# A change to a kernel

A Trainium2 kernel in raw Bass. Each change is traced through the code before it is run; then its result is given, and at the end why.

## The inputs

From the reference program:

~~~python
D_MODEL = 1024
BATCH = 1
SEQ = 256
DEPTH = 2
DEC_BATCH = 8
DEC_SEQ = 1
PAST_LEN = 2048
PAGE_SIZE = 128
N_META = 16
NH_M = 4
DH_M = 128
W_M = NH_M * DH_M
MLSTM_CHUNK = 128
C_CONV = 512
CONV_W = 31
H_A = 8
KV_A = 2
DH_A = 64
ROT_DIM = DH_A // 4
ROPE_THETA = 500000.0
WINDOW = 128
ATTN_BLOCK = WINDOW
D_FF = 2816
FFN_CONV_W = 3
IN_SIZES = (W_M, W_M, W_M, NH_M, NH_M, W_M, C_CONV, C_CONV, H_A * DH_A, KV_A * DH_A, KV_A * DH_A, 3 * D_MODEL)
IN_COLS = sum(IN_SIZES)
RMS_EPS = 1e-6
LN_EPS = 1e-5
kernel_name = "hybrid_mlstm_conformer_swa_step"
_drawn_inputs = setup_inputs
def setup_inputs(seed: int = 0) -> dict:
    key = jax.random.key(seed)
    ks = list(jax.random.split(key, 40))
    def nrm(shape, scale):
        return scale * jax.random.normal(ks.pop(), shape, jnp.float32)
    wb = min(WINDOW, PAST_LEN)
    d = {}
    d['x_prompt'] = nrm((BATCH, SEQ, D_MODEL), 1.0)
    d['x_sample'] = nrm((DEC_BATCH, DEC_SEQ, D_MODEL), 1.0)
    d['state_mlstm_c'] = nrm((DEPTH, DEC_BATCH, NH_M, DH_M, DH_M), 0.05)
    d['state_mlstm_n'] = nrm((DEPTH, DEC_BATCH, NH_M, DH_M), 0.1)
    d['state_mlstm_m'] = nrm((DEPTH, DEC_BATCH, NH_M), 1.0)
    d['state_conv'] = nrm((DEPTH, DEC_BATCH, CONV_W - 1, C_CONV), 0.5)
    d['cache_swa_k'] = nrm((DEPTH, DEC_BATCH, wb, KV_A, DH_A), 1.0)
    d['cache_swa_v'] = nrm((DEPTH, DEC_BATCH, wb, KV_A, DH_A), 1.0)
    d['state_ffn_conv'] = nrm((DEPTH, DEC_BATCH, FFN_CONV_W - 1, D_FF), 1.0)
    d['meta_tokens'] = nrm((N_META, D_MODEL), 1.0)
    d['norm1_g'] = 1.0 + nrm((DEPTH, D_MODEL), 0.02)
    d['w_in'] = nrm((DEPTH, D_MODEL, IN_COLS), D_MODEL ** -0.5)
    d['b_igate'] = nrm((DEPTH, NH_M), 0.1)
    d['b_fgate'] = 3.0 + nrm((DEPTH, NH_M), 0.5)
    d['w_mlstm_out'] = nrm((DEPTH, W_M, D_MODEL), W_M ** -0.5)
    d['w_dconv'] = nrm((DEPTH, CONV_W, C_CONV), CONV_W ** -0.5)
    d['b_dconv'] = nrm((DEPTH, C_CONV), 0.02)
    d['ln_conv_g'] = 1.0 + nrm((DEPTH, C_CONV), 0.02)
    d['ln_conv_b'] = nrm((DEPTH, C_CONV), 0.02)
    d['w_conv_out'] = nrm((DEPTH, C_CONV, D_MODEL), C_CONV ** -0.5)
    d['attn_sinks'] = nrm((DEPTH, H_A), 0.5)
    d['w_attn_out'] = nrm((DEPTH, H_A * DH_A, D_MODEL), (H_A * DH_A) ** -0.5)
    d['b_merge'] = nrm((DEPTH, 3 * D_MODEL), 0.02)
    d['w_out'] = nrm((DEPTH, D_MODEL, D_MODEL), D_MODEL ** -0.5)
    d['norm2_g'] = 1.0 + nrm((DEPTH, D_MODEL), 0.02)
    d['w_ffn_gate'] = nrm((DEPTH, D_MODEL, D_FF), D_MODEL ** -0.5)
    d['w_ffn_up'] = nrm((DEPTH, D_MODEL, D_FF), D_MODEL ** -0.5)
    d['w_ffn_conv'] = nrm((DEPTH, FFN_CONV_W, D_FF), FFN_CONV_W ** -0.5)
    d['b_ffn_conv'] = nrm((DEPTH, D_FF), 0.02)
    d['w_ffn_down'] = nrm((DEPTH, D_FF, D_MODEL), D_FF ** -0.5)
    d['final_norm_g'] = 1.0 + nrm((D_MODEL,), 0.02)
    return d
def setup_inputs(seed=0):
    import zlib
    import numpy as np
    out = dict(_drawn_inputs(seed))
    spreads = {}
    factors = {'attn_sinks': 5.553, 'b_merge': 3.838, 'final_norm_g': 2.797}
    for name, (base, spread) in spreads.items():
        noise = np.random.default_rng([zlib.crc32(name.encode()), seed]).standard_normal(out[name].shape)
        drawn = base * np.exp(spread * noise) if base else spread * noise
        out[name] = __import__('jax').numpy.asarray(drawn.astype(out[name].dtype))
    for name, factor in factors.items():
        out[name] = (out[name] * factor).astype(out[name].dtype)
    return out
~~~

## The kernel

This version passes the check below. Parts that the changes do not touch are left out, as marked.

~~~python
from contextlib import ExitStack
import numpy as np
import concourse.bass as bass
from concourse import mybir
F32 = mybir.dt.float32
F32R = mybir.dt.float32r
ALU = mybir.AluOpType
ACT = mybir.ActivationFunctionType
AX = mybir.AxisListType
P = 128
D_MODEL = 1024
SEQ = 256
# ... lines 13 to 18 left out
W_M = NH_M * DH_M
C_CONV = 512
CONV_W = 31
HIST = CONV_W - 1
H_A = 8
KV_A = 2
R_A = H_A // KV_A
DH_A = 64
ROT_DIM = DH_A // 4
ROPE_THETA = 500000.0
# ... lines 29 to 32 left out
LN_EPS = 1e-5
NP = N_META + SEQ
T = NP + NS
KD = D_MODEL // P
KC = C_CONV // P
# ... lines 38 to 69 left out
def constants():
# ... lines 71 to 78 left out
    inv = np.power(np.float32(ROPE_THETA), -np.arange(half, dtype=np.float32) / half).astype(np.float32)
    ang = (pos[None, :] * inv[:, None]).astype(np.float32).astype(np.float64)
# ... lines 81 to 104 left out
def weight_pieces():
    out = []
    def add(kind, i, nk, ncol, tiles, k0=0):
        out.append((kind, i, nk, ncol, tiles, k0))
    for kind, count in (("glub", 4), ("glua", 4), ("ka", 1), ("va", 1), ("qa", 4)):
        for i in range(count):
            add(kind, i, KD, P, [(kind, i)])
    add("if", 0, KD, 8, [("if", 0)])
# ... lines 113 to 119 stand in the diff
        add("out", i, KD, P, [("out", i)])
    for i in range(KF):
# ... lines 122 to 129 left out
PIECES = weight_pieces()
N_PIECES = len(PIECES)
SLOTS = 6
AHEAD = 4
assert N_PIECES % SLOTS == 0
# ... lines 135 to 141 stand in the diff
LAST_RUN = {(kind, t): r for r, (n, kind, t) in enumerate(RUNS)}
FIRST_RUN = {(kind, t): r for r, (n, kind, t) in reversed(list(enumerate(RUNS)))}
TILES = sorted(LAST_RUN, key=lambda k: LAST_RUN[k])
TILE_NO = {k: i for i, k in enumerate(TILES)}
ON_ACT = ("glub", "ka", "va", "qa", "km", "vm", "qm", "o", "g")
ACT_NO, DVE_NO = {}, {}
for _k in TILES:
    _d = ACT_NO if _k[0] in ON_ACT else DVE_NO
    _d[_k] = len(_d)
DMAS = [2 if k[0] in ("qa", "yc") or k[:2] == ("qm", 0) else 1 for k in PIECES]
RAW_THROUGH = []
for _n in range(N_PIECES):
# ... lines 154 to 156 left out
for _kind in ("out", "down"):
    for _t in range(KD):
        _n = RUNS[LAST_RUN[_kind, _t]][0] + (1 if _t < KD - 1 else 0)
# ... lines 160 to 165 stand in the diff
        return nk
# ... lines 167 to 171 left out
MASKS_THROUGH = [1, 2, 4, 6, 8, 10]
# ... lines 173 to 175 left out
def program(nc, ins, outs):
# ... lines 177 to 180 left out
    with ExitStack() as ctx:
# ... lines 182 to 196 left out
        zone = {}
# ... lines 198 to 200 left out
        def at(name, shape, offset_floats, dt=F32):
            size = int(np.prod(shape[1:]))
            assert offset_floats + size <= arena_floats, (name, offset_floats, size)
            zone[name] = (offset_floats, offset_floats + size)
            return nc.alloc_sbuf_tensor_at(name, shape, dt, offset=arena_at + 4 * offset_floats)
        TK = KC * T
        gates = at("gates", [P, 24, T], 0)
# ... lines 208 to 217 left out
        merged = at("merged", [P, KD, T], o)
        u_pad = at("u_pad", [P, KC, HIST + NP], o)
# ... lines 220 to 246 left out
        assert o <= zone["cache_k_rows"][0]
        prod = at("prod", [P, 2, T], zb)
        squares = at("squares", [P, 4, T], zb)
        vd = at("vd", [NS, NS, P], zone["cache_v_rows"][0])
        conv_rows = at("conv_rows", [HIST, C_CONV], zone["scores"][0])
        conv_rows_s = at("conv_rows_s", [NS, C_CONV], zone["scores"][0] + C_CONV)
        kv_rows = at("kv_rows", [P, 4 * P], zone["probs_t"][0])
        o = zone["va_rows"][0]
# ... lines 255 to 257 left out
        km_rows = at("km_rows", [P, 3, W_M], o); o += 3 * W_M
# ... lines 259 to 281 left out
        dw_b = at("dw_b", [P, NH_M, 2 * NS], o); o += 2 * NH_M * NS
        c_prompt = at("c_prompt", [P, NH_M, P], o); o += W_M
        assert o <= zone["cache_k_rows"][0]
        n_rows = at("n_rows", [36, P], zone["km_rows"][0])
        o = zone["o_sig"][0]
        s_keys = at("s_keys", [P, 2 * R_A * NS], o); o += 64
        s_rows = at("s_rows", [64, WINDOW + 8], o); o += WINDOW + 8
        p_keys = at("p_keys", [P, 64], o); o += 64
# ... lines 290 to 292 left out
        gate_buf = at("gate_buf", [P, 4, T], zone["o_sig"][0])
        last_gates = at("last_gates", [P, 10, KF], zone["ml_hi"][0])
        gate_rows = at("gate_rows", [110, 2, P], zone["ml_hi"][0] + 224)
# ... lines 296 to 301 left out
        ps_tile = [ctx.enter_context(nc.psum_tensor(f"ps_tile{i}", [P, 512], F32)) for i in range(3)]
        work = [ctx.enter_context(nc.psum_tensor(f"work{i}", [P, 512], F32)) for i in range(5)]
# ... lines 304 to 310 left out
        def sem(name, per_layer, before=0):
# ... lines 312 to 314 left out
        def value(name, l, k):
            per_layer, before = counts[name]
            return l * per_layer + before + k
# ... lines 318 to 320 left out
        raw_in = [sem(f"raw_in{i}", RAW_THROUGH[N_PIECES - SLOTS + i]) for i in range(SLOTS)]
# ... lines 322 to 334 left out
        runs_done = sem("runs_done", N_RUNS, 6)
# ... lines 336 to 349 left out
        ln_summed = sem("ln_summed", 2)
# ... lines 351 to 364 left out
        w_hi_ready = sem("w_hi_ready", N_PIECES)
# ... lines 366 to 381 left out
        ln_std = sem("ln_std", 1)
# ... lines 383 to 400 left out
        took_dve = sem("took_dve", len(DVE_NO), KD)
# ... lines 402 to 416 left out
        masked = sem("masked", MASKS_THROUGH[-1])
# ... lines 418 to 421 left out
        ln_inv = sem("ln_inv", 5)
# ... lines 423 to 436 left out
        w_split = [sem(f"w_split{i}", SPLIT_THROUGH[N_PIECES - SLOTS + i]) for i in range(SLOTS)]
# ... lines 438 to 478 left out
        def _(sp):
# ... lines 480 to 486 left out
            with nc.sync.Fori(0, DEPTH) as l:
# ... lines 488 to 525 left out
                def load_c(h):
                    if h == 0:
                        sp.wait_ge(att_lo_ready, value("att_lo_ready", l, 3))
                    if h >= 2:
                        sp.compute_val(value("nums_done", l, h - 1))
                        sp.wait_ge(c_stored[h % 2], value(f"c_stored{h % 2}", l, 16 * (h // 2)))
                        sp.wait_ge(nums_done, value("nums_done", l, h - 1))
                    sp.dma_start(c_head[h % 2][:, :, :], state_c[l, :, h].rearrange("b k v -> k b v")).then_inc(c_in[h % 2], 16)
                def store_c(h):
                    sp.wait_ge(c_new, value("c_new", l, 2 * h + 2))
                    sp.dma_start(s_c[l, :, h].rearrange("b k v -> k b v"), c_head[h % 2][:, :, :]).then_inc(c_stored[h % 2], 16)
# ... lines 537 to 551 left out
                def store_c_prompt():
                    sp.wait_ge(c_prompt_ready, value("c_prompt_ready", l, 4))
                    sp.dma_start(p_c[l, 0].rearrange("h k v -> k h v"), c_prompt[:, :, :]).then_inc(stored, 16)
                def store_n():
# ... lines 556 to 565 left out
                def stores_done():
                    sp.compute_val(value("kv_stored", l, 64))
                    sp.compute_val(value("stored", l, 16 * STORES))
                    sp.compute_val(value("runs_done", l, RUNS_THROUGH[N_PIECES - 2 - SLOTS]))
                    sp.wait_ge(conv_stored, value("conv_stored", l, 32))
                    sp.wait_ge(c_stored[0], value("c_stored0", l, 32))
                    sp.wait_ge(c_stored[1], value("c_stored1", l, 32))
# ... lines 573 to 581 stand in the diff
                        move()
                    used = RUNS_THROUGH[n - SLOTS] if n >= SLOTS else RUNS_THROUGH[n - SLOTS + N_PIECES] - N_RUNS
                    sp.wait_ge(runs_done, value("runs_done", l, used))
                    for dst, src in weight_source(l, n):
                        sp.dma_start(dst, src).then_inc(raw_in[n % SLOTS], 16)
# ... lines 587 to 592 left out
        def _(pe):
# ... lines 594 to 596 left out
            for c in range(KD):
                if c >= 4:
                    pe.wait_ge(took_dve, c - 3)
# ... lines 600 to 613 left out
            pe.wait_ge(took_dve, 5)
# ... lines 615 to 617 left out
            with nc.tensor.Fori(0, DEPTH) as l:
# ... lines 619 to 629 left out
                def project(pieces):
                    runs = []
                    for n in pieces:
# ... lines 633 to 636 left out
                        for j, tile in enumerate(tiles):
# ... lines 638 to 641 left out
                            if opens and t >= 3:
# ... lines 643 to 645 left out
                                else:
                                    pe.wait_ge(took_dve, value("took_dve", l, DVE_NO[old] + 1))
# ... lines 648 to 689 left out
                def turn_new_conv():
                    pe.wait_ge(took_dve, value("took_dve", l, DVE_NO["glua", KC - 1] + 1))
# ... lines 692 to 703 left out
                def rotate():
                    pe.wait_ge(hist_ready, value("hist_ready", l, 3))
                    pe.wait_ge(took_act, value("took_act", l, ACT_NO["qa", 3] + 1))
                    for i, bank in enumerate((0, 3, 4, 1, 2)):
                        if bank == 1:
                            pe.wait_ge(keys_ready, value("keys_ready", l, 2))
                        src = qa_t[:, i, :] if i < R_A else ka_t[:, :]
                        mm(work[bank][:, 0:T], con("rot"), src, start=True, stop=True).then_inc(rotated, 1)
                def move_f():
                    pe.wait_ge(took_dve, value("took_dve", l, DVE_NO["if", 0] + 1))
# ... lines 714 to 752 left out
                def score_unit(u):
# ... lines 754 to 763 left out
                def turn_probs(u):
# ... lines 765 to 778 left out
                def values_unit(u):
# ... lines 780 to 791 left out
                def turn_ml(i):
                    t0, n = BLOCKS[i]
                    bk, bv = ((0, 1), (2, 3), (0, 1))[i]
                    if i == 0:
                        pe.wait_ge(took_act, value("took_act", l, ACT_NO["vm", 3] + 1))
                        pe.wait_ge(masked, value("masked", l, MASKS_THROUGH[-1]))
# ... lines 798 to 807 left out
                def turn_a_wt():
                    pe.wait_ge(dw_ready, value("dw_ready", l, 2))
                    pe.wait_ge(att_lo_ready, value("att_lo_ready", l, 3))
                    for i, (t0, n) in enumerate(BLOCKS):
                        for c, row in ((8 * i, a_row), (8 * i + 4, wt_row)):
                            mm(work[4][0:n, c:c + 4], row[:, t0:t0 + n], ident[0:4, 0:4], start=True, stop=True)
                def spread_dw():
                    for h in range(NH_M):
                        m = mm(work[4][:, 32 + 16 * h:48 + 16 * h], con("sel", 4)[:, h * P:(h + 1) * P], cdw_row[:, NP:NP + 2 * NS],
                               start=True, stop=True)
                    m.then_inc(dw_spread, 1)
# ... lines 819 to 827 left out
                def outer(i):
                    h, half = divmod(i, 2)
                    pe.wait_ge(vd_ready, value("vd_ready", l, h + 1))
                    if i == 0:
                        pe.wait_ge(sk_rows_ready, value("sk_rows_ready", l, 2))
                    else:
                        pe.wait_ge(c_new, value("c_new", l, i))
                    mm(work[3][:, 0:512], dk_rows[:, h * P:(h + 1) * P],
                       vd[:, 4 * half:4 * half + 4, :].rearrange("p b v -> p (b v)"), start=True, stop=True).then_inc(outer_done, 1)
                def nums_sample(h):
                    pe.wait_ge(c_new, value("c_new", l, 2 * h + 2))
                    for b in range(NS):
                        m = mm(work[4][:, T + h * NS + b:T + h * NS + b + 1], c_head[h % 2][:, b, :], qm_t[:, h, NP + b:NP + b + 1],
                               start=True, stop=True)
                    m.then_inc(nums_done, 1)
                def score_ml(h):
# ... lines 844 to 852 left out
                def nums_prompt(h):
# ... lines 854 to 861 left out
                    k = [km_rows[0:ns, blk, h * P:(h + 1) * P] for blk, ns, _, _, _ in SOURCES]
# ... lines 863 to 875 left out
                def sum_conv():
# ... lines 877 to 881 left out
                    m.then_inc(ln_summed, 1)
                def sum_conv_squares():
# ... lines 884 to 886 left out
                    m.then_inc(ln_summed, 1)
# ... lines 888 to 894 left out
                def spread_inverse():
                    pe.wait_ge(dots_inv, value("dots_inv", l, 2))
                    pe.wait_ge(ln_std, value("ln_std", l, 1))
# ... lines 898 to 902 left out
                def turn_gates():
                    pe.wait_ge(last_gate_kept, value("last_gate_kept", l, KF))
                    for half in range(2):
                        m = turn(work[1][0:110, half * P:(half + 1) * P],
# ... lines 907 to 968 stand in the diff
            for i, (t0, n) in enumerate(Y_BLOCKS):
# ... lines 970 to 982 left out
            eng.wait_ge(runs_done, value("runs_done", l, LAST_RUN[tile] + 1))
        @block.scalar
        def _(act):
            go = nc.scalar.activation
            def root_mean(w_sum, n, eps, src, dst, signal):
                act.wait_ge(*w_sum)
                go(dst, src, ACT.Sqrt, bias=eps, scale=1.0 / n).then_inc(signal, 1)
            for c in range(KD):
                act.wait_ge(took_dve, c + 1)
# ... lines 992 to 994 left out
            with nc.scalar.Fori(0, DEPTH) as l:
# ... lines 996 to 999 left out
                def norm(k):
                    root_mean((squares_summed, value("squares_summed", l, KD * k)), D_MODEL, RMS_EPS, work[0][:, 0:T], rms[:, :], rms_ready)
# ... lines 1002 to 1009 left out
                def take(tile):
                    kind, t = tile
                    src = ps_tile[TILE_NO[tile] % 3]
                    if kind == "gate":
# ... lines 1014 to 1016 left out
                        go(last_gates[:, :, t], src[:, T - 10:T], ACT.Copy).then_inc(last_gate_kept, 1)
                        go(gate_buf[:, t % 4, :], src[:, 0:T], ACT.Identity, bias=vcol("b_ffn", t),
# ... lines 1019 to 1023 left out
                    src = src[:, 0:T]
                    if kind == "glub":
                        o = go(sig_b[:, t, :], src, ACT.Sigmoid)
# ... lines 1027 to 1037 left out
                def square(kind, t):
                    k = (KD if kind == "down" else 0) + t
                    act.wait_ge(took_dve, value("took_dve", l, DVE_NO[kind, t] + 1))
# ... lines 1041 to 1077 left out
                def take_sample_scores():
                    act.wait_ge(s_scored, value("s_scored", l, 1))
                    go(s_keys[:, 0:32], work[1][:, P:P + 32], ACT.Copy)
                    go(s_keys[:, 32:64], work[2][:, P:P + 32], ACT.Copy).then_inc(s_keys_ready, 1)
                def exp_sample():
                    act.wait_ge(s_max, value("s_max", l, 6))
                    go(s_rows[:, 0:WINDOW + 1], s_rows[:, 0:WINDOW + 1], ACT.Exp, bias=samp_small[:, 1:2],
                       accum_out=samp_small[:, 2:3]).then_inc(s_exp, 1)
                    go(samp_small[:, 3:4], sink_s, ACT.Exp, bias=samp_small[:, 1:2]).then_inc(s_exp, 1)
                def take_sample_probs():
                    act.wait_ge(s_turned, value("s_turned", l, 2))
                    go(p_keys[:, :], work[1][:, P:P + 64], ACT.Copy).then_inc(s_p_ready, 1)
# ... lines 1090 to 1092 left out
                def exp_unit(u):
# ... lines 1094 to 1102 left out
                def take_probs(u):
# ... lines 1104 to 1111 left out
                def block_att_hi(blk):
                    q0, nq = BLOCKS[blk]
                    act.wait_ge(pv_done, value("pv_done", l, 2 * blk + 2))
                    go(att_hi[:, :, q0:q0 + nq], work[4][:, 0:R_A * nq].rearrange("p (j q) -> p j q", j=R_A), ACT.Copy)\
                        .then_inc(att_hi_ready, 1)
# ... lines 1117 to 1124 left out
                def exp_decay(h):
                    act.wait_ge(decay_arg, value("decay_arg", l, 3 * h + 3))
                    go(decay_d[:, 0:416], decay_d[:, 0:416], ACT.Exp, scale=-1.0).then_inc(decay_ready, 1)
                    go(decay_d[0:N_META, 416:432], decay_d[0:N_META, 416:432], ACT.Exp, scale=-1.0).then_inc(decay_ready, 1)
                def take_nums(h):
                    act.wait_ge(num_done, value("num_done", l, h + 1))
                    go(num_all[:, h, 0:NP], work[2][:, 0:NP], ACT.Copy).then_inc(num_ready, 1)
                    go(c_prompt[:, h, :], work[2][:, NP:NP + P], ACT.Copy).then_inc(c_prompt_ready, 1)
                    go(n_all[:, 32 + h:33 + h], work[2][:, NP + P:NP + P + 1], ACT.Copy).then_inc(n_kept, 1)
# ... lines 1134 to 1136 left out
                def silu_conv():
                    for c in range(KC):
                        act.wait_ge(ln_inv, value("ln_inv", l, c + 2))
                        go(uc[:, c, :], uc[:, c, :], ACT.Silu, bias=vcol("ln_b", c)).then_inc(conv_silu, 1)
                    for c in range(KC):
                        act.wait_ge(conv_silu, value("conv_silu", l, c + 1))
                        go(conv_hi[:, c, :], uc[:, c, :], ACT.Copy).then_inc(conv_hi_ready, 1)
# ... lines 1144 to 1158 left out
                def merged_his(n):
                    for kind, t in PIECES[n][4]:
                        act.wait_ge(merged_ready, value("merged_ready", l, KD + t + 1))
                        go(h_hi[:, t, :], merged[:, t, :], ACT.Copy).then_inc(merged_hi_ready, 1)
                def silus(n):
                    for _, t in PIECES[n][4]:
                        act.wait_ge(took_dve, value("took_dve", l, DVE_NO["gate", t] + 1))
                        go(gate_buf[:, t % 4, :], gate_buf[:, t % 4, :], ACT.Silu).then_inc(gate_silu, 1)
                def act_his(n):
                    for _, t in PIECES[n][4]:
                        act.wait_ge(took_dve, value("took_dve", l, DVE_NO["up", t] + 1))
# ... lines 1170 to 1173 left out
                split_hi(0)
                norm(0)
# ... lines 1176 to 1182 stand in the diff
                        if LAST_RUN[tile] < RUNS_THROUGH[n]:
                            take(tile)
                    if n + AHEAD < N_PIECES:
                        split_hi(n + AHEAD)
                    for kind, t in PIECES[n][4]:
# ... lines 1188 to 1235 stand in the diff
                    if kind == "gate":
                        silus(n)
# ... lines 1238 to 1241 left out
            root_mean((squares_summed, value("squares_summed", DEPTH, 0)), D_MODEL, RMS_EPS, work[0][:, 0:T], rms[:, :], rms_ready)
# ... lines 1243 to 1248 left out
        def _(pool):
            tt = nc.gpsimd.tensor_tensor
            with nc.gpsimd.Fori(0, DEPTH) as l:
                def split_lo(n):
                    nk, ncol = PIECES[n][2], PIECES[n][3]
                    if dve_share(nk, ncol) < nk:
                        pool.wait_ge(w_hi_ready, value("w_hi_ready", l, n + 1))
                        r, h, lo = split_views(n, dve_share(nk, ncol), nk)
                        tt(lo, r, h.bitcast(F32), ALU.subtract).then_inc(w_split[n % SLOTS], 1)
                def scale_c(h):
                    pool.wait_ge(c_in[h % 2], value(f"c_in{h % 2}", l, 16 * (h // 2 + 1)))
                    pool.wait_ge(dk_ready, value("dk_ready", l, 1))
                    c = c_head[h % 2][:, :, :]
                    tt(c, c, dw_b[:, h, NS:2 * NS].unsqueeze(2).to_broadcast([P, NS, P]), ALU.mult).then_inc(c_scaled, 1)
                def spread_v(h):
                    if h == 0:
                        pool.wait_ge(sk_rows_ready, value("sk_rows_ready", l, 2))
                    else:
                        pool.wait_ge(outer_done, value("outer_done", l, 2 * h))
                    tt(vd[:, :, :], v_rows_s[:, h * P:(h + 1) * P].unsqueeze(1).to_broadcast([NS, NS, P]),
                       ident[0:NS, 0:NS].unsqueeze(2).to_broadcast([NS, NS, P]), ALU.mult).then_inc(vd_ready, 1)
# ... lines 1270 to 1272 left out
                        tt(num_all[:, h, :], num_all[:, h, :], o_sig[:, h, :], ALU.mult).then_inc(num_gated, 1)
# ... lines 1274 to 1286 stand in the diff
            tt, ts, stt = nc.vector.tensor_tensor, nc.vector.tensor_scalar, nc.vector.scalar_tensor_tensor
            dve.wait_ge(const_in, 16)
            for c in range(KD):
                dve.wait_ge(x_turned, c + 1)
                dve.tensor_copy(x[:, c, :], work[c % 4][:, 0:T]).then_inc(took_dve, 1)
            dve.wait_ge(tables_in, 16)
            def inverse_root(w):
                dve.wait_ge(rms_ready, w)
                dve.reciprocal(rms_inv[:, :], rms[:, :]).then_inc(rms_inv_ready, 1)
            with nc.vector.Fori(0, DEPTH) as l:
                def split_lo(n):
                    nk, ncol = PIECES[n][2], PIECES[n][3]
                    dve.wait_ge(w_hi_ready, value("w_hi_ready", l, n + 1))
                    r, h, lo = split_views(n, 0, dve_share(nk, ncol))
                    tt(lo, r, h.bitcast(F32), ALU.subtract).then_inc(w_split[n % SLOTS], 1)
                def norm(k):
                    inverse_root(value("rms_ready", l, k + 1))
                    if k == 0:
                        split_lo(1)
                        split_lo(2)
# ... lines 1307 to 1318 left out
                def take(tile):
                    kind, t = tile
                    if tile not in DVE_NO:
                        return
                    bank = ps_tile[TILE_NO[tile] % 3]
                    src = bank[:, 0:T]
                    tile_ready(dve, l, tile)
                    if kind == "glua":
                        dve.wait_ge(took_act, value("took_act", l, ACT_NO["glub", t] + 1))
                        tt(u_pad[:, t, HIST:HIST + NP], src[:, 0:NP], sig_b[:, t, 0:NP], ALU.mult)
                        o = tt(u_new[:, t, :], src[:, NP:T], sig_b[:, t, NP:T], ALU.mult)
# ... lines 1330 to 1344 stand in the diff
                        buf = gate_buf[:, t % 4, :]
# ... lines 1346 to 1348 left out
                        stt(buf[:, 1:NP], src[:, 0:NP - 1], vcol("w_ffn", KF + t), buf[:, 1:NP], ALU.mult, ALU.add).then_inc(gate_conv, 1)
# ... lines 1350 to 1352 left out
                        o = stt(buf[:, 2:NP], src[:, 0:NP - 2], vcol("w_ffn", t), buf[:, 2:NP], ALU.mult, ALU.add)
                    elif kind == "up":
# ... lines 1355 to 1361 stand in the diff
                    for i in range(first, min(first + count, KC * CONV_W)):
                        tap, c = divmod(i, KC)
                        w, dst, src = vcol("w_dconv", i), uc[:, c, 0:NP], u_pad[:, c, tap:tap + NP]
                        if tap == 0:
                            if c == 0:
                                dve.wait_ge(took_dve, value("took_dve", l, DVE_NO["glua", KC - 1] + 1))
                                dve.wait_ge(pad_zero, value("pad_zero", l, 1))
                            ts(dst, src, w, vcol("b_dconv", c), ALU.mult, ALU.add).then_inc(tap_done, 1)
                        else:
                            dve.wait_ge(tap_done, value("tap_done", l, i - KC + 1))
                            stt(dst, src, w, dst, ALU.mult, ALU.add).then_inc(tap_done, 1)
# ... lines 1373 to 1424 left out
                def softmax_sample_1():
# ... lines 1426 to 1437 left out
                def softmax_sample_2():
# ... lines 1439 to 1442 left out
                    dve.reciprocal(sm[:, 5:6], sm[:, 4:5]).then_inc(s_max, 1)
# ... lines 1444 to 1447 left out
                def output_sample():
                    dve.wait_ge(s_pv_done, value("s_pv_done", l, 1))
                    tt(att_s[:, :, :], work[1][:, P + 64:P + 96].rearrange("p (j b) -> p j b", j=R_A),
                       va_t[:, NP:T].unsqueeze(1).to_broadcast([P, R_A, NS]), ALU.mult).then_inc(s_out, 1)
# ... lines 1452 to 1457 stand in the diff
                    blk, g, q0, nq, k0, nk, per_bank = units_of(u)
# ... lines 1459 to 1466 left out
                    for bank in range(R_A // per_bank):
                        c = bank * per_bank * nk
                        stt(scores[0:nq, u % 2, c:c + per_bank * nk].rearrange("p (j k) -> p j k", j=per_bank),
                            work[bank][0:nq, 0:per_bank * nk].rearrange("p (j k) -> p j k", j=per_bank), DH_A ** -0.5,
                            mask.unsqueeze(1).to_broadcast([nq, per_bank, nk]), ALU.mult, ALU.add).then_inc(masked, 1)
                    dve.wait_ge(masked, value("masked", l, MASKS_THROUGH[u]))
# ... lines 1473 to 1480 left out
                def softmax_unit_2(u):
# ... lines 1482 to 1486 left out
                    dve.reciprocal(sm[0:nq, 8:12], sm[0:nq, 8:12]).then_inc(unit_p, 1)
# ... lines 1488 to 1490 left out
                def block_att_lo(blk):
                    q0, nq = BLOCKS[blk]
                    dve.wait_ge(att_hi_ready, value("att_hi_ready", l, blk + 2))
                    tt(att_lo[:, :, q0:q0 + nq], work[4][:, 0:R_A * nq].rearrange("p (j q) -> p j q", j=R_A),
                       att_hi[:, :, q0:q0 + nq].bitcast(F32), ALU.subtract).then_inc(att_lo_ready, 1)
# ... lines 1496 to 1499 left out
                def km_weighted(i):
# ... lines 1501 to 1503 left out
                    tt(km_rows[0:n, i, :].rearrange("p (h d) -> p h d", h=NH_M),
# ... lines 1505 to 1517 left out
                def decay_args(h):
                    dve.wait_ge(ml_scored, value("ml_scored", l, h + 1))
                    if h >= 1:
                        dve.wait_ge(dots_done, value("dots_done", l, h))
                    for blk, ns, t0, nt, c in SOURCES:
                        stt(decay_d[0:ns, c:c + nt], work[0][0:ns, t0:t0 + nt], a_wt[0:ns, blk, h:h + 1], con("pmask", ns)[:, 0:nt],
                            ALU.subtract, ALU.add).then_inc(decay_arg, 1)
                def decayed_scores(h):
                    dve.wait_ge(decay_ready, value("decay_ready", l, 2 * h + 2))
                    tt(decay_d[:, 0:416], decay_d[:, 0:416], work[1][:, 0:416], ALU.mult).then_inc(ml_p_ready, 1)
                    tt(decay_d[0:N_META, 416:432], decay_d[0:N_META, 416:432], work[1][0:N_META, 416:432], ALU.mult)\
                        .then_inc(ml_p_ready, 1)
                def add_outer(i):
                    h, half = divmod(i, 2)
                    dve.wait_ge(outer_done, value("outer_done", l, i + 1))
                    dve.wait_ge(c_scaled, value("c_scaled", l, h + 1))
                    c = c_head[h % 2][:, 4 * half:4 * half + 4, :].rearrange("p b v -> p (b v)")
                    tt(c, c, work[3][:, :], ALU.add).then_inc(c_new, 1)
                def centre():
                    dve.wait_ge(ln_summed, value("ln_summed", l, 1))
                    for c in range(KC):
                        stt(uc[:, c, :], work[0][:, 0:T], -1.0 / C_CONV, uc[:, c, :], ALU.mult, ALU.add).then_inc(centred, 1)
                def norm_conv():
                    inv = u_pad[:, 1, 0:T]
                    dve.wait_ge(ln_std, value("ln_std", l, 1))
                    dve.reciprocal(inv, u_pad[:, 0, 0:T]).then_inc(ln_inv, 1)
                    dve.wait_ge(ln_inv, value("ln_inv", l, 1))
                    for c in range(KC):
                        stt(uc[:, c, :], uc[:, c, :], vcol("ln_g", c), inv, ALU.mult, ALU.mult).then_inc(ln_inv, 1)
                def conv_los():
# ... lines 1548 to 1550 left out
                def invert_dots():
# ... lines 1552 to 1554 left out
                    dve.reciprocal(km_t[:, 2, :], km_t[:, 2, :]).then_inc(dots_inv, 1)
# ... lines 1556 to 1563 left out
                def merged_los(n):
                    for kind, t in PIECES[n][4]:
                        dve.wait_ge(merged_hi_ready, value("merged_hi_ready", l, t + 1))
                        tt(h_lo[:, t, :], merged[:, t, :], h_hi[:, t, :].bitcast(F32), ALU.subtract).then_inc(merged_lo_ready, 1)
# ... lines 1568 to 1571 left out
                split_lo(0)
                norm(0)
                split_lo(3)
# ... lines 1575 to 1631 stand in the diff
                        taps((n - CONV_FROM) * TAPS_A_STEP, TAPS_A_STEP)
# ... lines 1633 to 1640 left out
OUTPUTS = [(1, SEQ, D_MODEL), (NS, 1, D_MODEL)] + [
    shape for b, prompt in ((1, True), (NS, False)) for shape in (
        (DEPTH, b, NH_M, DH_M, DH_M), (DEPTH, b, NH_M, DH_M), (DEPTH, b, NH_M), (DEPTH, b, HIST, C_CONV),
# ... lines 1644 to 1653 left out
        ins.append(nc.dram_tensor(name, a.shape, F32, kind="ExternalInput").ap())
# ... lines 1655 to 1659 left out
~~~

## The check

Each version is built for the chip and then run in the instruction-level simulator with its race detector on. The run must end, and the outputs must be finite and agree with the reference within bounds. A version can fail by a data race, a semaphore race, a deadlock, NaN or inf, wrong values, a read of memory that it has not written, or a refusal by the build. The simulator fills memory that was never written with NaN and refuses most reads of bytes that still belong to an earlier tile. The race detector takes semaphore waits and drains, with what follows from them, as order. Queue order serves between TensorE's matmuls and transposes, except in the row-tile case below; on another engine it does not order a compute instruction's write after an earlier compute instruction's read, whatever the distance. It also counts as data races, when nothing orders them, two engines on one PSUM bank and 32-partition quadrant, reads included; two matmuls from different row tiles of one tiling mode into one bank and quadrant; and two Pool instructions in which different Q7 cores both read or both write the same 16 partitions, the cores being counted from each operand's start partition. A wait on an engine's compute instruction covers its earlier compute instructions. Most reads of SBUF or PSUM bytes last written under another tensor's name are refused, padding included.

## Change 1, to the kernel above

~~~diff
--- before.py
+++ after.py
@@ -113,7 +113,7 @@
     for kind, count in (("km", 4), ("vm", 4), ("qm", 4), ("o", 4), ("g", 24)):
         for i in range(count):
             add(kind, i, KD, P, [(kind, i)])
-    for kind in ("yb", "yc", "ya"):
+    for kind in ("yc", "yb", "ya"):
         for i in range(4):
             add(kind, i, KC, 2 * P, [(kind, 2 * i), (kind, 2 * i + 1)])
     for i in range(KD):
@@ -135,7 +135,6 @@
 W_COLS = {"glub": GLU_B, "glua": GLU_A, "ka": K_A, "va": K_A + P, "if": IF_G, "km": K_M, "vm": V_M, "qm": Q_M,
           "o": O_G, "g": G_PRE}
 STEP = {(p[0], p[1]): n for n, p in reversed(list(enumerate(PIECES)))}
-STAGE = [(n - 1) // 2 if n < 14 and n % 2 else n // 2 if n >= 14 and n % 2 == 0 else -1 for n in range(N_PIECES)]
 RUNS = [(n, kind, t) for n, p in enumerate(PIECES) for kind, t in p[4]]
 N_RUNS = len(RUNS)
 RUNS_THROUGH = [sum(1 for r in RUNS if r[0] <= n) for n in range(N_PIECES)]
@@ -160,6 +159,12 @@
         SUM_AFTER.setdefault(max(_n, STEP["out", 3]), []).append((_kind, _t))
 UNITS = [(blk, g) for blk in range(3) for g in range(2)]
 CONV_FROM, TAPS_A_STEP = 8, 4
+SCORES_AT = [21 + 2 * u for u in range(6)]
+TURN_AT = [s + 3 for s in SCORES_AT]
+VALUES_AT = [s + 5 for s in SCORES_AT]
+ML_AT = [43 + 2 * h for h in range(4)]
+OUTER_AT = [44, 45, 46, 47, 50, 51, 52, 53]
+NUMS_AT = [OUTER_AT[2 * h + 1] + 1 for h in range(4)]
 POOL_K = 4
 def dve_share(nk, ncol):
     if ncol == 8:
@@ -573,9 +578,9 @@
                     sp.wait_ge(kv_stored, value("kv_stored", l, 64))
                     sp.wait_ge(stored, value("stored", l, 16 * STORES))
                 other = {0: [load_vectors], 6: [load_states], 14: [store_conv], 24: [store_kv], 28: [store_m],
-                         42: [lambda: load_c(0), lambda: load_c(1)],
-                         48: [lambda: store_c(0)], 50: [lambda: load_c(2)], 52: [lambda: store_c(1)], 54: [lambda: load_c(3)],
-                         56: [lambda: store_c(2)], 60: [store_c_prompt], 64: [lambda: store_c(3)], 68: [store_n],
+                         43: [lambda: load_c(0), lambda: load_c(1)],
+                         50: [lambda: store_c(0)], 52: [lambda: load_c(2), lambda: store_c(1)], 54: [lambda: load_c(3)],
+                         57: [lambda: store_c(2)], 59: [lambda: store_c(3)], 60: [store_c_prompt], 64: [store_n],
                          90: [shift_windows], 132: [store_ffn], N_PIECES - 2: [stores_done]}
                 for n in range(N_PIECES):
                     for move in other.get(n, ()):
@@ -907,62 +912,63 @@
                                  last_gates[:, 5 * half:5 * half + 5, :].rearrange("p t c -> p (t c)"), ident)
                     m.then_inc(gates_turned, 1)
                 for n in range(N_PIECES):
-                    stage = STAGE[n]
+                    if n in SCORES_AT[1:]:
+                        pe.wait_ge(masked, value("masked", l, MASKS_THROUGH[SCORES_AT.index(n) - 1]))
                     if n in GROUPS:
                         project([n, n + 1, n + 2])
                     elif n - 1 not in GROUPS and n - 2 not in GROUPS:
                         project([n])
                     for kind, t in SUM_AFTER.get(n, ()):
                         sum_squares(t, value("sq_act", l, (KD if kind == "down" else 0) + t + 1))
-                    if stage == 2:
+                    if n == 5:
                         turn_conv_history()
-                    if stage == 3:
+                    if n == 8:
                         turn_new_conv()
+                    if n == 9:
                         turn_keys()
-                    if stage == 6:
+                    if n == 14:
                         rotate()
-                    if stage == 7:
+                    if n == 15:
                         move_f()
-                    if stage == 8:
+                    if n == 16:
                         turn_kv()
                         score_sample()
-                    if stage == 9:
+                    if n == 17:
                         turn_sample_scores()
-                    if stage == 10:
+                    if n == 19:
                         turn_sample_probs()
-                    if stage == 11:
+                    if n == 20:
                         values_sample()
-                    if 13 <= stage < 19:
-                        values_unit(stage - 13)
-                    if 12 <= stage < 18:
-                        turn_probs(stage - 12)
-                    if 11 <= stage < 17:
-                        score_unit(stage - 11)
-                    if stage == 18:
+                    if n in VALUES_AT:
+                        values_unit(VALUES_AT.index(n))
+                    if n in TURN_AT:
+                        turn_probs(TURN_AT.index(n))
+                    if n in SCORES_AT:
+                        score_unit(SCORES_AT.index(n))
+                    if n == 39:
+                        turn_a_wt()
+                        spread_dw()
                         turn_ml(0)
                         turn_ml(1)
-                        turn_a_wt()
-                        spread_dw()
-                    if stage == 19:
+                    if n == 41:
                         turn_ml(2)
                         turn_sample_ml()
-                    if 22 <= stage < 30 and stage % 2 == 0:
-                        nums_sample((stage - 22) // 2)
-                    if 20 <= stage < 28:
-                        outer(stage - 20)
-                    if 21 <= stage < 25:
-                        nums_prompt(stage - 21)
-                    if 20 <= stage < 24:
-                        score_ml(stage - 20)
-                    if stage == 24:
+                    if n in NUMS_AT:
+                        nums_sample(NUMS_AT.index(n))
+                    if n in OUTER_AT:
+                        outer(OUTER_AT.index(n))
+                    if n - 2 in ML_AT:
+                        nums_prompt(ML_AT.index(n - 2))
+                    if n in ML_AT:
+                        score_ml(ML_AT.index(n))
+                    if n == 51:
                         sum_conv()
-                    if stage == 25:
+                    if n == 53:
                         sum_conv_squares()
-                    if stage == 26:
                         spread_m()
-                    if stage == 28:
+                    if n == 55:
                         turn_n()
-                    if stage == 29:
+                    if n == 58:
                         spread_inverse()
                     if n == STEP["down", 1]:
                         turn_gates()
@@ -1176,7 +1182,6 @@
                 split_hi(3)
                 take_ffn_history()
                 for n in range(N_PIECES):
-                    stage = STAGE[n]
                     if n == STEP["gate", 0]:
                         norm(1)
                     for tile in PIECES[n][4]:
@@ -1188,48 +1193,49 @@
                         if kind in ("out", "down") and LAST_RUN[kind, t] < RUNS_THROUGH[n]:
                             square(kind, t)
                     kind = PIECES[n][0]
-                    if stage == 2:
+                    if n == 6:
                         take_history()
-                    if stage == 3:
+                    if n == 9:
                         take_conv_rows()
+                    if n == 10:
                         take_keys()
-                    if stage == 8:
+                    if n == 16:
                         log_forget()
+                        take_sample_scores()
                         take_kv()
-                        take_sample_scores()
+                    if n == 18:
+                        exp_sample()
+                    if n == 19:
+                        take_sample_probs()
+                    if n == 21:
                         weights_ml()
-                    if stage == 9:
-                        exp_sample()
-                    if stage == 10:
-                        take_sample_probs()
-                    if stage == 11:
                         sample_att_hi()
-                    if stage in (14, 16, 18):
-                        block_att_hi((stage - 14) // 2)
-                    if 12 <= stage < 18:
-                        take_probs(stage - 12)
-                    if 11 <= stage < 17:
-                        exp_unit(stage - 11)
-                    if stage == 18:
+                    if n - 1 in SCORES_AT:
+                        exp_unit(SCORES_AT.index(n - 1))
+                    if n in TURN_AT:
+                        take_probs(TURN_AT.index(n))
+                    if n - 1 in VALUES_AT[1::2]:
+                        block_att_hi(VALUES_AT.index(n - 1) // 2)
+                    if n == 40:
                         take_ml_rows(0)
                         take_ml_rows(1)
-                    if stage == 19:
+                    if n == 42:
                         take_ml_rows(2)
                         take_sample_ml()
-                    if 21 <= stage < 25:
-                        take_nums(stage - 21)
-                    if 20 <= stage < 24:
-                        exp_decay(stage - 20)
-                    if stage == 24:
+                    if n - 1 in ML_AT:
+                        exp_decay(ML_AT.index(n - 1))
+                    if n - 3 in ML_AT:
+                        take_nums(ML_AT.index(n - 3))
+                    if n == 52:
                         square_conv()
-                    if stage == 25:
+                    if n == 54:
                         root_mean((ln_summed, value("ln_summed", l, 2)), C_CONV, LN_EPS, work[1][:, 0:T], u_pad[:, 0, 0:T], ln_std)
-                        silu_conv()
-                    if stage == 28:
+                    if n == 56:
                         sample_nums()
                         denominators()
                         take_n()
-                    if stage == 29:
+                        silu_conv()
+                    if n == 60:
                         ml_his()
                     if kind == "ya":
                         merged_his(n)
@@ -1274,13 +1280,12 @@
                 for n in range(AHEAD):
                     split_lo(n)
                 for n in range(N_PIECES):
-                    stage = STAGE[n]
                     if n + AHEAD < N_PIECES:
                         split_lo(n + AHEAD)
-                    if stage in (19, 21, 23, 25):
-                        scale_c((stage - 19) // 2)
-                        spread_v((stage - 19) // 2)
-                    if stage == 28:
+                    if n + 2 in OUTER_AT[0::2]:
+                        scale_c(OUTER_AT.index(n + 2) // 2)
+                        spread_v(OUTER_AT.index(n + 2) // 2)
+                    if n == 57:
                         gate_nums()
         @block.vector
         def _(dve):
@@ -1330,15 +1335,15 @@
                     elif kind == "if":
                         dve.wait_ge(tiny_in, value("tiny_in", l, 16 * 5))
                         o = ts(if_rows[:, :], bank[0:8, 0:T], bias_if, None, ALU.add)
-                    elif kind == "yb":
-                        o = tt(merged[:, t, :], src, gates[:, KD + t, :], ALU.mult)
-                    elif kind in ("yc", "ya"):
-                        u = t if kind == "yc" else KD + t
+                    elif kind == "yc":
+                        o = tt(merged[:, t, :], src, gates[:, 2 * KD + t, :], ALU.mult)
+                    elif kind in ("yb", "ya"):
+                        u = t if kind == "yb" else KD + t
                         if u >= 2:
                             dve.wait_ge(merged_ready, value("merged_ready", l, u - 1))
                         else:
-                            dve.wait_ge(took_dve, value("took_dve", l, DVE_NO["yb", KD - 1] + 1))
-                        o = tt(prod[:, t % 2, :], src, gates[:, (2 * KD if kind == "yc" else 0) + t, :], ALU.mult)
+                            dve.wait_ge(took_dve, value("took_dve", l, DVE_NO["yc", KD - 1] + 1))
+                        o = tt(prod[:, t % 2, :], src, gates[:, (KD if kind == "yb" else 0) + t, :], ALU.mult)
                     elif kind in ("out", "down"):
                         o = tt(x[:, t, :], x[:, t, :], src, ALU.add)
                     elif kind == "gate":
@@ -1355,7 +1360,7 @@
                         dve.wait_ge(gate_silu, value("gate_silu", l, t + 1))
                         o = tt(gate_buf[:, t % 4, :], gate_buf[:, t % 4, :], src, ALU.mult)
                     o.then_inc(took_dve, 1)
-                    if kind in ("yc", "ya"):
+                    if kind in ("yb", "ya"):
                         dve.wait_ge(took_dve, value("took_dve", l, DVE_NO[tile] + 1))
                         tt(merged[:, t, :], merged[:, t, :], prod[:, t % 2, :], ALU.add).then_inc(merged_ready, 1)
                 def taps(first, count):
@@ -1452,6 +1457,7 @@
                     dve.wait_ge(s_out, value("s_out", l, 1))
                     tt(att_s[:, :, :], att_s[:, :, :], work[2][:, 2 * P:2 * P + 32].rearrange("p (j b) -> p j b", j=R_A), ALU.add)\
                         .then_inc(s_out, 1)
+                def sample_att_lo():
                     dve.wait_ge(att_hi_ready, value("att_hi_ready", l, 1))
                     tt(att_lo[:, :, NP:T], att_s[:, :, :], att_hi[:, :, NP:T].bitcast(F32), ALU.subtract).then_inc(s_lo, 1)
                 def softmax_unit_1(u):
@@ -1575,57 +1581,58 @@
                 nc.vector.memset(u_pad[:, :, 0:HIST], 0.0).then_inc(pad_zero, 1)
                 for n in range(N_PIECES):
                     kind = PIECES[n][0]
-                    stage = STAGE[n]
                     if n == STEP["gate", 0]:
                         norm(1)
                     for tile in PIECES[n][4]:
                         if LAST_RUN[tile] < RUNS_THROUGH[n]:
                             take(tile)
-                    if stage == 4:
+                    if n + AHEAD < N_PIECES:
+                        split_lo(n + AHEAD)
+                    if n == 10:
                         conv_sample()
-                    if stage == 6:
+                    if n == 14:
                         rope()
                         self_products()
-                    if stage == 8:
+                    if n == 17:
+                        softmax_sample_1()
+                    if n == 18:
+                        softmax_sample_2()
+                    if n == 19:
                         row_stage()
-                    if stage == 9:
-                        softmax_sample_1()
-                        softmax_sample_2()
-                    if stage == 11:
+                    if n == 20:
                         output_sample()
-                    if 12 <= stage < 18:
-                        softmax_unit_2(stage - 12)
-                    if stage in (14, 16, 18):
-                        block_att_lo((stage - 14) // 2)
-                    if 11 <= stage < 17:
-                        softmax_unit_1(stage - 11)
-                    if stage == 18:
+                    if n - 2 in SCORES_AT:
+                        softmax_unit_2(SCORES_AT.index(n - 2))
+                    if n == 22:
+                        sample_att_lo()
+                    if n - 1 in VALUES_AT[1::2]:
+                        block_att_lo(VALUES_AT.index(n - 1) // 2)
+                    if n in SCORES_AT:
+                        softmax_unit_1(SCORES_AT.index(n))
+                    if n == 39:
                         take_a_wt()
                         sample_dk()
                         km_weighted(0)
                         km_weighted(1)
-                    if stage == 19:
+                    if n == 41:
                         km_weighted(2)
-                    if 20 <= stage < 24:
-                        decay_args(stage - 20)
-                    if 20 <= stage < 28:
-                        add_outer(stage - 20)
-                    if 20 <= stage < 24:
-                        decayed_scores(stage - 20)
-                    if stage == 24:
+                    if n in ML_AT:
+                        decay_args(ML_AT.index(n))
+                    if n in OUTER_AT:
+                        add_outer(OUTER_AT.index(n))
+                    if n - 1 in ML_AT:
+                        decayed_scores(ML_AT.index(n - 1))
+                    if n == 51:
                         centre()
-                    if stage == 25:
+                    if n == 55:
                         norm_conv()
-                    if stage == 26:
+                    if n == 57:
                         conv_los()
-                    if stage == 28:
                         invert_dots()
-                    if stage == 29:
+                    if n == 59:
                         divide_nums()
                     if kind == "ya":
                         merged_los(n)
-                    if n + AHEAD < N_PIECES:
-                        split_lo(n + AHEAD)
                     if kind == "up":
                         act_los(n)
                     if CONV_FROM <= n < CONV_FROM + 31:
~~~

### Trace

1. Hunks in order.
- `weight_pieces`: the y kinds become yc, yb, ya.
- `STAGE` goes; `SCORES_AT`, `TURN_AT`, `VALUES_AT`, `ML_AT`, `OUTER_AT` and `NUMS_AT` come in.
- SP: the `load_c`, `store_c`, `store_c_prompt` and `store_n` moves change pieces (c_head, c_prompt).
- PE: every step gets a piece number, and a `masked` wait comes before `project` at the later score pieces (work banks 0 to 4).
- ACT: the same renumbering; `silu_conv` leaves the `root_mean` piece (54) and runs at 56 (u_pad, uc, work[1]).
- Pool: `scale_c`, `spread_v` and `gate_nums` move (c_head, vd, num_all).
- DVE take: yc now writes `merged` directly; yb and ya go through `prod` (`merged_ready`, `took_dve`).
- DVE: `sample_att_lo` is split out, `split_lo(n + AHEAD)` moves forward, and `norm_conv` goes to piece 55, `conv_los` and `invert_dots` to 57.

2. Piece numbers: glub 0–3, glua 4–7, ka 8, va 9, qa 10–13, if 14, km 15–18, vm 19–22, qm 23–26, o 27–30, g 31–54 (24 pieces). The y pieces begin at 55, four per kind with two tiles each: yc 55–58, yb 59–62, ya 63–66. The old stage 25 was piece 50, stage 26 was 52 and stage 29 was 58.

3. Do the y operands exist in the new order? yc carries attention output. `VALUES_AT` is 26, 28, ..., 36, and `block_att_lo` runs at 29, 33 and 37, well before 55. yb carries the convolution, with `silu_conv` at 56 and `conv_los` at 57, before 59. ya carries the mLSTM, with `ml_his` at 60, before 63. The gate indices agree: yc uses `2 * KD + t`, yb uses `KD + t`, ya uses `t`. This closes.

4. `merged_ready` counts: yb waits from `u = t`, so t=2 waits for 1 and t=7 for 6. ya waits from `u = KD + t`, so t=0 waits for 7 and t=7 for 14. yb tiles 0 and 1 wait for the last yc tile through `DVE_NO["yc", KD - 1] + 1`. `merged_his` still waits for `KD + t + 1`, which counts ya as second. The counts hold.

5. c_head: `outer(i)` at 44..47 and 50..53, `add_outer` at the same pieces. `scale_c`/`spread_v` run at 42, 44, 48, 50, two before 44, 46, 50, 52. `nums_sample` runs at 46, 48, 52, 54. SP's load(2) at 52 waits for `nums_done` 1 and `c_stored0` 16, whose store sits at 50. Could Pool stall in a cycle? Pool at 48 waits in `scale_c(2)` for a load that SP issues at 52. SP reaches 52 after the weights through 51, where loading piece 51 needs `runs_done` through 45. PE reaches 45 using splits through 45, and Pool issued `split_lo(52)` before `scale_c(2)`. `load_c(2)` also needs `nums_done` 1, from PE at 46, and `store_c(1)` at 52 needs `c_new` 4, from DVE at 47. Pool's earlier work covers both.
For `scale_c(3)` at 50: load 3 sits at SP 54, needing `runs_done` through 47 and `nums_done` 2 from PE at 48; Pool is already past `split_lo(54)`. No cycle shows.

6. The moved `norm_conv`: which bytes does it use? Two consecutive layout lines read `merged = at("merged", [P, KD, T], o)` and `u_pad = at("u_pad", [P, KC, HIST + NP], o)`. Neither advances `o` between them, so both start at the same offset. With T = 280 and HIST + NP = 302, `merged[:, 0, :]` is floats 0–279 and `merged[:, 1, :]` is 280–559. `u_pad[:, 0, 0:T]` is floats 0–279 and `u_pad[:, 1, 0:T]` is 302–581. The names alias.

7. Who writes and reads these at 54 and 55? ACT at 54 runs `root_mean((ln_summed, ...), ..., u_pad[:, 0, 0:T], ln_std)`, writing floats 0–279. DVE at 55 first runs `for tile in PIECES[n][4]: ... take(tile)`, and piece 55 is ("yc", 0), ("yc", 1). Each has its only run in that piece, so `LAST_RUN[tile] < RUNS_THROUGH[55]` holds. The take is `tt(merged[:, t, :], src, gates[:, 2 * KD + t, :], ALU.mult)`, writing floats 0–559. Only afterwards does `norm_conv` run `dve.wait_ge(ln_std, value("ln_std", l, 1))` and `dve.reciprocal(inv, u_pad[:, 0, 0:T])`. Before the change, `norm_conv` stood at 50 and the first `merged` write at 55, so the alias was dead by then.

8. Is the ACT write at 54 ordered against the DVE write at 55 by something else? The take passes `tile_ready`, which is `runs_done`. PE's run of the yc tile 0 needs its ps_tile bank free: the tile three earlier is g 21, released by `took_act` at ACT's piece 52. Tile 1 needs g 22, piece 53. Both releases precede `root_mean` at 54. PE's weights for 55 come from `split_hi(55)` at ACT piece 51. DVE at 54 does `split_lo(58)`, which waits for `w_hi_ready` 59; ACT signals that at 54, before `root_mean`. PE's `ln_summed` 2 feeds ACT, and no result of `root_mean` returns to PE before the yc take. Outside `project`, the new PE waits at 54 and 55 are `c_new` and whatever `turn_n` needs. No printed wait carries `ln_std` to DVE before the take. The engines are independent and ordered only by semaphores, as the Trainium skill's architecture page says. The two writes to floats 0–279 are unordered.

9. What follows even on a friendly schedule? If ACT wrote first, `merged[:, 0, :]` overwrites the deviation and `reciprocal` reads bytes last written under `merged`'s name, which the checker refuses; it then writes `inv` over floats 302–581, damaging `merged` tiles 1 and 2's space. If DVE wrote first, ACT spoils yc tile 0. Every schedule loses.

10. The split of `silu_conv` to 56 uses `ln_inv` c + 2 from `norm_conv` at 55: ordered. `sample_att_lo` at 22 waits for `att_hi_ready` 1 from ACT at 21: ordered. The moved `split_lo` keeps its `w_hi_ready` wait.

11. Ranking: the ACT write of `u_pad[:, 0]` against the DVE write of `merged[:, 0]` is unordered on every schedule and is met at the DVE write, one instruction stretch before the foreign-name read in `norm_conv`. The forecast is therefore a data race, with the refused read as the next candidate and wrong values behind it.

Verdict before the run: it fails with a data race (chance of passing: 3 in 100).

### Result

The version failed with a data race.

~~~text
RaceCondition: Single-core race (core 0)
WRITE(merged_64) without proper synchronization with prior op WRITE(u_pad_65) which is Activation instruction #219, but this WRITE is only synchronized with Activation instructions through #218.
Prior Instruction I-6963 : ACT Activation wait:S[ln_summed]>=R[Activation_tmp_6465] out=[dt.float32@u_pad_65_set:[[1208, 128], [1, 280]]] in=[dt.float32@work1_set:[[512, 128], [1, 280]], 0.00001, 0.001953125, 0] func=ActivationFunctionType.Sqrt  update:S[ln_std]++1
Current Instruction I-9656 : DVE TensorTensor wait:S[runs_done]>=R[DVE_tmp_9653] out=[dt.float32@merged_64_set:[[2240, 128], [1, 280]]] in=[dt.float32@ps_tile1_set:[[512, 128], [1, 280]], dt.float32@gates_55_set+4480:[[6720, 128], [1, 280]]] op=AluOpType.mult  update:S[took_dve]++1
~~~

## Trying a fix

Steps 6 and 7 found this fault: prior I-6963, the ACT Sqrt into `u_pad_65`, signals `ln_std`; current I-9656, a DVE TensorTensor into `merged_64`, waits only for `runs_done`, reaching Activation #218. One cure is to end the convolution before yc; later yc writes can also be ordered after the `conv_los` reads, in case `uc` lies under `merged`.

~~~diff
--- before.py
+++ after.py
@@ -1231,9 +1231,9 @@
                     if n == 54:
                         root_mean((ln_summed, value("ln_summed", l, 2)), C_CONV, LN_EPS, work[1][:, 0:T], u_pad[:, 0, 0:T], ln_std)
+                        silu_conv()
                     if n == 56:
                         sample_nums()
                         denominators()
                         take_n()
-                        silu_conv()
                     if n == 60:
                         ml_his()
@@ -1337,4 +1337,5 @@
                         o = ts(if_rows[:, :], bank[0:8, 0:T], bias_if, None, ALU.add)
                     elif kind == "yc":
+                        dve.wait_ge(took_dve, value("took_dve", l, DVE_NO[tile]))
                         o = tt(merged[:, t, :], src, gates[:, 2 * KD + t, :], ALU.mult)
                     elif kind in ("yb", "ya"):
@@ -1625,8 +1626,8 @@
                     if n == 51:
                         centre()
-                    if n == 55:
+                    if n == 54:
                         norm_conv()
+                        conv_los()
                     if n == 57:
-                        conv_los()
                         invert_dots()
                     if n == 59:
~~~

DVE passes `ln_std` and, through `conv_los`, likely `conv_hi_ready` before any yc write, so the Sqrt, the reads of `inv` and the Silu work are ordered. From tile 1 on, the `took_dve` wait also covers the `conv_los` reads. ACT signals `w_hi_ready` 59 before `root_mean`, and PE gives `ln_summed` 2 at 53, so no cycle shows. The risk is another left-out alias or a second fault of the renumbering; a pass is somewhat more likely than not. Chance of passing: 66 in 100.

The patched version passed the check.

The pass confirms that ending the convolution before the first yc take cures the fault; the patched version was not run on a chip. It gives up pieces 55, 56 and 57 for `norm_conv`, `silu_conv` and `conv_los`. The order of the `inv` reads, and `uc` under `merged`, were guesses at left-out lines. The `took_dve` wait, untested alone, makes each yc take wait for the one before, likely more order than needed.

## Why change 1 failed

The rule is the check's: two engines' writes to the same bytes need an order made by semaphores, and the Trainium skill's architecture page says that engines synchronize only through them. Before the change `norm_conv` stood at piece 50, so the borrowed `u_pad` space was finished with before `merged` was first written at 55. A chip would be harmed too: `norm_conv` reads the deviation after the take has issued, so whichever write lands last, either the deviation or yc tile 0 is lost.

The trace in hindsight. The forecast of a data race was right. Steps 6 to 8 decided it, and they hold. Step 5's finding that no cycle shows is borne out for the simulator by the patched version, which keeps the piece numbers of the `c_head` steps. Step 8 leans on `tile_ready`, printed only in its `runs_done` line, and on the left-out waits of `project`; the message confirms both the wait and the missing order. Step 1 is false in one detail that does not bear on the fault: `store_c_prompt` is listed among the moves that change pieces, but it stands at piece 60 both before and after.

To carry over. When a change moves a step that borrows another tensor's bytes later in a schedule, compare the allocation offsets and check that the owner's first write still waits for the borrower's last access.
